# A change to a kernel

A Trainium2 kernel in raw Bass. Each change is traced through the code before it is run; then its result is given, and at the end why.

## The inputs

From the reference program:

~~~python
D_MODEL = 1024
BATCH = 1
SEQ = 256
DEPTH = 2
CHUNK = 64
Q_BLOCK = 128
RMS_EPS = 1e-6
LN_EPS = 1e-5
ROPE_THETA = 500000.0
ROPE_FRACTION = 4
DIFF_HEADS = D_MODEL // 256
DIFF_HEAD_DIM = 64
DIFF_WIDTH = DIFF_HEADS * 2 * DIFF_HEAD_DIM
CONV_CHANNELS = D_MODEL - DIFF_WIDTH
CONV_WIDTH = 31
SSM_CHANNELS = D_MODEL // 4
SSM_GROUP = 16
SSM_GROUPS = SSM_CHANNELS // SSM_GROUP
SSM_STATE = 64
DT_MIN = 1e-3
DT_MAX = 1e-1
MLA_V_DIM = 128
MLA_HEADS = (D_MODEL - SSM_CHANNELS) // MLA_V_DIM
MLA_NOPE_DIM = 128
MLA_ROPE_DIM = 64
MLA_Q_RANK = D_MODEL // 4
MLA_KV_RANK = D_MODEL // 8
MLA_ROPE_THETA = 10000.0
D_FF = -(-8 * D_MODEL // (3 * 256)) * 256
EVEN_IN = 3 * DIFF_WIDTH + 2 * CONV_CHANNELS
ODD_IN = SSM_CHANNELS + MLA_Q_RANK + MLA_KV_RANK + MLA_ROPE_DIM
GRID_W = 64
CTX_LEN = 256
HEAD_DIM = 64
NA_HEADS = 8
NA_WIN_H = 8
NA_WIN_W = 16
GQA_Q_HEADS = 8
GQA_KV_HEADS = 2
GQA_REP = GQA_Q_HEADS // GQA_KV_HEADS
NA_WIDTH = NA_HEADS * HEAD_DIM
EPS = 1e-6
def setup_inputs(seed=0):
    out = dict(first_inputs(seed))
    for name, value in second_inputs(seed + 1).items():
        if name != "x":
            out[name + "_2"] = value
    return out
def setup_inputs(seed=0):
    import zlib
    import numpy as np
    out = dict(_drawn_inputs(seed))
    spreads = {}
    factors = {'l0_mix_post': 2.814,
     'l0_subln': 3.302,
     'l0_conv_ln_g': 3.852,
     'l0_conv_ln_b': 3.678,
     'l0_ffn_pre': 3.1,
     'l0_ffn_post': 4.4,
     'l1_mix_pre': 4.204,
     'l1_mix_post': 5.059,
     'l1_a_re': 8.0,
     'l1_a_im': 2.829,
     'l1_log_dt': 3.027,
     'l1_b_re': 4.218,
     'l1_b_im': 3.778,
     'l1_c_re': 3.853,
     'l1_c_im': 4.103,
     'l1_b_glu': 8.0,
     'l1_q_norm': 8.0,
     'l1_kv_norm': 5.542,
     'l1_ffn_pre': 4.02,
     'l1_ffn_post': 6.093,
     'b_mod_2': 5.56,
     'norm1_2': 8.0,
     'na_rpb_2': 8.0,
     'q_gain_2': 8.0,
     'k_gain_2': 8.0,
     'norm2_2': 5.361,
     'final_norm_2': 2.82}
    for name, (base, spread) in spreads.items():
        noise = np.random.default_rng([zlib.crc32(name.encode()), seed]).standard_normal(out[name].shape)
        drawn = base * np.exp(spread * noise) if base else spread * noise
        out[name] = __import__('jax').numpy.asarray(drawn.astype(out[name].dtype))
    for name, factor in factors.items():
        out[name] = (out[name] * factor).astype(out[name].dtype)
    return out
~~~

## The kernel

This version passes the check below. Parts that the changes do not touch are left out, as marked.

~~~python
from contextlib import ExitStack
import numpy as np
import concourse.bass as bass
from concourse import mybir
F32 = mybir.dt.float32
F32R = mybir.dt.float32r
I32 = mybir.dt.int32
ALU = mybir.AluOpType
ACT = mybir.ActivationFunctionType
AX_X = mybir.AxisListType.X
P = 128
D = 1024
SEQ = 256
TT = SEQ // P
KD = D // P
FF = -(-8 * D // (3 * 256)) * 256
HALF = 1024
RING = 6
LINE = 24
# ... lines 20 to 27 stand in the diff
NEG = -1.0e30
DH, DHEADS, DW = 64, D // 256, D // 2
CONV_C, CONV_W, CONV_T = D // 2, 31, (D // 2) // P
SSM_C, SSM_T, SSM_J = D // 4, (D // 4) // P, 8
MH, MN, MR, MV = 6, 128, 64, 128
HD, NAH, GQH, GKV = 64, 8, 8, 2
RPB_R, RPB_C = 15, 31
CTX, XS = 0, 1
ARENA = 18560
VEC = [("l0_mix_pre", 8), ("l0_ffn_pre", 8), ("l1_mix_pre", 8), ("l1_ffn_pre", 8), ("norm1_0", 8), ("norm1_1", 8),
       ("norm2_0", 8), ("norm2_1", 8), ("q_norm", 2), ("kv_norm", 1), ("dw_w", CONV_T * CONV_W), ("dw_b", CONV_T),
       ("ln_g", CONV_T), ("ln_b", CONV_T), ("b_glu", SSM_T), ("d_skip", SSM_T), ("a_re", SSM_J), ("a_im", SSM_J),
       ("log_dt", SSM_J), ("b_mod", 96), ("c", 16)]
ROW = [("subln", 128), ("lq1", 64), ("lk1", 64), ("lq2", 64), ("lk2", 64), ("q_gain_0", 64), ("k_gain_0", 64),
       ("q_gain_1", 64), ("k_gain_1", 64)]
CON = [("ident", 128), ("colmask", 64), ("cos_a", 16), ("sin_a", 16),
       ("cos_d", 64), ("sin_d", 64), ("cos_x", 64), ("sin_x", 64), ("modsum", 48), ("count", 16)]
def columns(table):
    at, out = 0, {}
    for name, n in table:
        out[name] = (at, at + n)
        at += n
    return out, at
VCOL, NV = columns(VEC)
RCOL, NR = columns(ROW)
CCOL, NC = columns(CON)
def constants():
    f = np.float32
    c = np.zeros((P, NC), f)
    def put(name, a):
        c[:, CCOL[name][0]:CCOL[name][1]] = np.asarray(a, f).reshape(P, -1)
    put("ident", np.eye(P))
    w, u = np.arange(P)[:, None] % 64, np.arange(64)[None, :]
    start = np.clip(w - 8, 0, 48)
    put("colmask", np.where((u >= start) & (u < start + 16), 0.0, NEG))
    strip, half = np.arange(P)[:, None] // 32, np.arange(48)[None, :] // 24
    put("modsum", (np.arange(P)[:, None] % 32 == np.arange(48)[None, :] % 24) & (strip % 2 == half))
    put("count", np.broadcast_to(np.arange(16), (P, 16)))
    def tokens(a):
        return a.reshape(TT, P, -1).transpose(1, 0, 2)
    def angles(rot, theta):
        inv = f(theta) ** (-np.arange(0, rot, 2, dtype=f) / f(rot))
        return np.arange(SEQ, dtype=f)[:, None] * inv[None, :]
    for name, a in (("a", angles(16, 500000.0)), ("d", angles(64, 10000.0))):
        put("cos_" + name, tokens(np.cos(a)))
        put("sin_" + name, tokens(np.sin(a)))
    inv = f(10000.0) ** (-np.arange(0, 32, 2, dtype=f) / f(32))
    t = np.arange(SEQ)
    a = np.concatenate([(t // 64).astype(f)[:, None] * inv, (t % 64).astype(f)[:, None] * inv], -1)
    put("cos_x", tokens(np.cos(a)))
    put("sin_x", tokens(np.sin(a)))
    return c
def lay_out(x):
    f = np.float32
    def cols(a):
# ... lines 83 to 108 left out
    return {
# ... lines 110 to 115 left out
        "x": np.asarray(x["x"]).reshape(SEQ, D), "ctx": np.asarray(x["ctx_2"]).reshape(SEQ, D),
# ... lines 117 to 124 left out
class Plan:
    def __init__(self):
        self.count, self.tiles, self.order, self.first, self.source = 0, {}, [], {}, {}
        self.tile_no, self.evacuated = {}, 0
        self.first_pair, self.pair_no = {}, 0
        self.whole, self.mod_taken, self.mod_end = [], [0, 0], [0, 0]
    def gemm(self, name, w, widths, at=None, pair=None, halves=1, modulated=(), k_groups=None):
        self.order.append(name)
        if pair is not None:
            self.pair_no += (pair - self.pair_no) % 3
        self.first_pair[name] = self.pair_no
        self.pair_no += len(widths)
        self.first[name] = self.count
        tiles, col, rows = [], 0, w.shape[0] // P
        for n, width in enumerate(widths):
            col = at[n] if at else col
            tiles.append((col, width, []))
            col += width
        groups = k_groups or [range(half * rows // halves, (half + 1) * rows // halves) for half in range(halves)]
        for ks in groups:
            for n, (col, width, parts) in enumerate(tiles):
                step = min(rows, {512: 2, 256: 4, 192: 4, 384: 2}[width])
                for k in ks[::step]:
                    self.source[self.count] = (w, k, step, col, width)
                    parts.append((self.count, k, step))
                    self.count += 1
                    if n in modulated:
                        self.modulation_chunk(*modulated[n])
        self.tiles[name] = tiles
        self.tile_no[name] = self.evacuated
        self.evacuated += len(tiles)
    def ffn(self, name, gate, up, down):
        self.order.append(name)
        self.first[name] = self.count
        self.source[name] = (gate, up, down)
        self.count += FF_CH
    def modulation(self, name, l, w, n):
        self.order.append(name)
        self.first[name] = self.count
        for _ in range(n):
            self.modulation_chunk(l, w)
    def modulation_chunk(self, l, w):
        tile, part = divmod(self.mod_taken[l], KD // 2)
        self.source[self.count] = (w, 2 * part, 2, 512 * tile, 512)
        self.whole.append(self.count)
        self.mod_taken[l] += 1
        self.count += 1
        self.mod_end[l] = self.count
    def split(self, end):
        return end - sum(j < end for j in self.whole)
    def end(self, name):
        at = self.order.index(name) + 1
        return self.first[self.order[at]] if at < len(self.order) else self.count
def build(nc, a, out):
    plan = Plan()
# ... lines 180 to 186 stand in the diff
    plan.ffn("ffn0", a["l0_w_gate"], a["l0_w_up"], a["l0_w_down"])
    plan.modulation("mod1_in", 1, w_mod[1], 4)
    plan.gemm("in1", a["l1_w_in"], [512, 192])
    plan.modulation("mod1_lat", 1, w_mod[1], 3)
    each = {n: (1, w_mod[1]) for n in range(3)}
    plan.gemm("uq", a["l1_w_uq"], [384] * 3, modulated=each)
# ... lines 193 to 199 stand in the diff
    plan.ffn("ffn1", a["l1_w_gate"], a["l1_w_up"], a["l1_w_down"])
    for s, l in ((CTX, 0), (XS, 0), (CTX, 1), (XS, 1)):
        n = f"{'cx'[s]}{l}"
        if n == "c1":
            plan.gemm("in_c1", w_in2[l], [512, 512, 256], at=[512, 1024, 2048], pair=2)
            continue
        plan.gemm(f"in_{n}", w_in2[l], [512, 256] + [512] * 7,
                  at=[1536, 2048, 0, 512, 1024, 2304, 2816, 3328, 3840], pair=2)
        plan.gemm(f"pa_{n}", a["w_pa_2"][l], [512] * 2, pair=2)
        plan.gemm(f"pb_{n}", a["w_pb_2"][l], [512] * 2)
        plan.gemm(f"o_{n}", a["w_o_2"][l], [512] * 2)
        f_in = a["w_ffn_in_2"][l]
        plan.ffn(f"ffn_{n}", f_in[:, 0:FF], f_in[:, FF:2 * FF], a["w_ffn_out_2"][l])
    FFNS = [n for n in plan.order if n.startswith("ffn")]
    split_at, n_split = {}, 0
    for n, pairs in (("mix0", 4), ("out0", 4), ("ffn0", 4), ("mix1", 4), ("lat1", 2), ("out1", 1), ("ffn1", 4),
                     ("mix_c0", 4), ("y_c0", 4), ("m_c0", 4), ("ffn_c0", 4), ("mix_x0", 4), ("y_x0", 4), ("m_x0", 4),
                     ("ffn_x0", 4), ("mix_c1", 4), ("mix_x1", 4), ("y_x1", 4), ("m_x1", 4), ("ffn_x1", 4)):
        split_at[n] = n_split
        n_split += pairs
    NORMS = ["mix0", "ffn0", "mix1", "ffn1", "mix_c0", "ffn_c0", "mix_x0", "ffn_x0", "mix_c1", "mix_x1", "ffn_x1"]
    norm_no = {n: i for i, n in enumerate(NORMS)}
    RES = ["out0", "ffn0", "out1", "ffn1", "o_c0", "ffn_c0", "o_x0", "ffn_x0", "o_x1", "ffn_x1"]
    res_no = {n: i for i, n in enumerate(RES)}
    GATED = RES[4:]
    gate_no = {n: i for i, n in enumerate(GATED)}
    AHEAD = {"mix_c0": "ffn1", "mix_x0": "ffn_c0", "mix_c1": "ffn_x0"}
    EARLY = [*AHEAD, "mix_x1"]
    UNDIVIDED = {"mix0": None, "ffn0": "out0", "mix1": "ffn0", "ffn1": "out1"}
    SPREAD = ["ffn_c0", "ffn_x0", "ffn_x1"]
    col_no = {n: i for i, n in enumerate([*UNDIVIDED, *SPREAD])}
    early_no = {n: i for i, n in enumerate(EARLY)}
    x_half_at = {n: TT * i for i, n in enumerate(RES[0:4])}
    late_no = {n: i for i, n in enumerate(LATE_MOD)}
    FIRST_LOWS = 4
    POOL_STATES = 3
    STEPS, PRELUDE, LEAD = NAH + GQH, 5, 2
    FAR_TURNS = {5: ((), (4, 5)), 6: ((6,), ())}
    ATTN = {"mla": 2 * MH, "c0": 2 * (NAH + GQH), "x0": 2 * (NAH + GQH), "x1": 2 * (NAH + GQH)}
    unit_at, n_units = {}, 0
    for n, u in ATTN.items():
        unit_at[n] = n_units
        n_units += u
    head_at = {n: u // 2 for n, u in unit_at.items()}
    y_at = {"mla": 0, "c0": MH, "x0": MH + 8, "x1": MH + 16}
    qt_at = {"c0": 0, "x0": 7, "c1": 14, "x1": 17}
    with ExitStack() as stack:
        def sb(name, shape, dt=F32, st=stack):
            return st.enter_context(nc.sbuf_tensor(name, shape, dt))
        def sem(name):
            return stack.enter_context(nc.semaphore(name))
        ones, avg = sb("ones", [P, P]), sb("avg", [P, P])
        con = sb("con", [P, NC])
        vec = sb("vec", [P, NV])
        row = sb("row", [P, NR])
# ... lines 255 to 262 left out
        X = sb("X", [P, TT, D])
        Y = sb("Y", [P, TT, D])
        xh = sb("xh", [P, KD, SEQ], F32R)
        xl = sb("xl", [P, KD, SEQ], F32R)
        xf = sb("xf", [P, 2, 512])
        gain = sb("gain", [P, D])
# ... lines 269 to 273 left out
        extra = sb("extra", [P, TT * D])
# ... lines 275 to 307 left out
        turns_f = bt[1].rearrange("p a b -> p (a b)")[:, 0:256].rearrange("p (j n) -> p j n", j=SSM_J)
        turns_i = bt[1].rearrange("p a b -> p (a b)")[:, 256:512].rearrange("p (j n) -> p j n", j=SSM_J).bitcast(I32)
        diagonal = [tap_ring[:, i, :] for i in range(16)] + [Y[:, 0, P * i:P * i + P] for i in range(8)] +\
                   [Y[:, 1, P * i:P * i + P] for i in range(8)]
        PE_TAPS = 2 * CONV_W
        used["ff1"] = KEEP + 2 * SSM_J * P
        sg1, h1 = view("ff1", TT, GU_W), view("ff1", TT, GU_W)
        late_raw = {"ffn1": view("ff1", KD, SEQ, at=KEEP + 3456)}
        sums = view("ff1", MOD_BLOCKS, 2, SEQ)
        late_sums = {"ffn1": [sums[:, d] for d in range(MOD_BLOCKS)]}
        used["l1"] = KEEP
        cz = [view("l1", SSM_J, P), view("l1", SSM_J, P)]
        proj_at = used["l1"]
        proj = view("l1", TT, 704)
        q1 = view("l1", TT, MH * (MN + MR))
        v1 = view("l1", TT, MH * MV)
        qnT, knT = view("l1", MH, SEQ), view("l1", MH, SEQ)
        qrT = view("l1", MH // 2, SEQ)
        krT = xf[:, 1, :].rearrange("p (two n) -> p two n", two=2)
        p1 = view("l1", 3, SEQ)
        uT1 = Y[:, :, MH * MN:]
        pT1 = view("l1", 2, 2, SEQ, at=proj_at)
        k1 = Y[:, :, 0:MH * MN]
        qr = xf[:, :, 0:384]
        key_strip = p1.rearrange("p a b -> p (a b)")[:, 2 * SEQ - 64:]
        spun = extra[:, TT * D - 512:]
        scanned = extra[:, TT * D - 1024:TT * D - 512]
        z_cos = extra[:, TT * D - 1536:TT * D - 1024]
        z_sin = view("l1", 512, at=ARENA - 512)
        yv, zv = z_cos, scanned
        wglu = Y[:, 0, 0:512].rearrange("p (k n) -> p k n", k=2)
        gates = view("b2", TT, 2 * D)
        qT, gqT = view("b2", 4, SEQ), view("b2", 4, SEQ)
        p2 = view("b2", 2, 512)
        pT_at = used["b2"]
        pT2 = view("b2", 2, 4, SEQ)
        bias_at = used["b2"]
        bias = view("b2", NAH, 6, 64)
        kT, vv = [None, None], [None, None]
        gkT, gv = [None, None], [None, None]
        for s in (CTX, XS):
            kT[s], vv[s] = view("b2", 4, SEQ), view("b2", TT, 512)
            gkT[s], gv[s] = view("b2", GKV, SEQ), view("b2", TT, P)
        kdup, rspread = xf[:, :, 0:2 * P], xf[:, :, 2 * P:]
        m2 = view("b2", TT, D, at=bias_at)
        early = gates[:, 0, :].rearrange("p (t d) -> p t d", t=TT)
        gain2 = gates[:, 1, 0:D]
        gst_c1 = view("b2", TT, (GQH + GKV) * HD, at=pT_at)
        gst = gates[:, :, 2 * D - (GQH + GKV) * HD:]
        p_slots = [p2[:, 0, :], p2[:, 1, :], gain[:, 0:512], gain[:, 512:]]
        O = Y.rearrange("p t d -> p (t d)")
        rope_x = O[:, TT * D - (GQH + GKV) * HD:]
        sg2, h2 = view("b2", TT, GU_W, at=pT_at), view("b2", TT, GU_W, at=pT_at + TT * GU_W)
        late_raw["ffn_c0"] = view("b2", KD, SEQ, at=2 * TT * D)
        late_sums["ffn_c0"] = [s.rearrange("p (s n) -> p s n", s=2) for s in
                               [p2[:, i, :] for i in range(2)] +
                               [view("b2", 512, at=pT_at + 2 * TT * GU_W + 512 * i) for i in range(2)] +
                               [Y[:, t, 512 * i:512 * i + 512] for t in range(TT) for i in range(2)] +
                               [xf[:, i, :] for i in range(2)]]
        bank = [stack.enter_context(nc.psum_tensor(f"bank{i}", [P, 512], F32)) for i in range(8)]
        scratch, modbank = bank[6], bank[7]
        qk_bank0 = [bank[4], bank[5], bank[0], bank[1]]
        b_bank = [bank[6], bank[0], bank[1], bank[6]]
        lat_bank, ut_bank, drive_bank, state_bank, mla_out = (bank[2], bank[5]), bank[0], [bank[6], bank[4]], bank[5], bank[3]
        accb = [[bank[0], bank[1]], [bank[2], bank[3]]]
        gub, gub0 = bank[4:6], bank[0:2]
        def C_(name):
            return con[:, CCOL[name][0]:CCOL[name][1]]
        def V_(name, k=None):
            s, e = VCOL[name]
            return vec[:, s:e] if k is None else vec[:, s + k:s + k + 1]
        def R_(name):
            return row[:, RCOL[name][0]:RCOL[name][1]]
        ident = C_("ident")
        def qk_banks(name, s):
            keys = [kT[s][:, 0:2, :], kT[s][:, 2:4, :]]
            if name == "c1":
                return list(zip(keys + [gkT[s]], (bank[6], bank[7], bank[6])))
            near = [(dst, bank[6 + b % 2]) for b, dst in enumerate((qT[:, 0:2, :], qT[:, 2:4, :], *keys))]
            return near + [(dst, bank[7]) for dst in (gqT[:, 0:2, :], gqT[:, 2:4, :], gkT[s])]
        def unit_bank(u):
            return bank[(u + 2) % 4]
        def words(t):
            return t.bitcast(F32)
        took = [0]
        def scalars(n):
            took[0] += n
            assert took[0] <= 400
            return small[:, took[0] - n:took[0]]
        zero, eps6, eps5 = scalars(1), scalars(1), scalars(1)
        sumsq, std, rstd, sumsq4, spare = scalars(TT), scalars(TT), scalars(TT), scalars(4), scalars(1)
        back, back_q, root_bias = scalars(TT), scalars(TT), scalars(TT)
        nmax, rsum, rinv, rinv2 = scalars(4), scalars(4), scalars(4), scalars(8)
        rsum2 = scalars(8)
        mx0, sm0, rv0 = scalars(16), scalars(16), scalars(16)
        lamp, lam = scalars(2), scalars(1)
        osq, osd, ors = scalars(8), scalars(8), scalars(8)
        lsq, lsd, lrs = scalars(4), scalars(4), scalars(4)
        gsq, gsd, grs = scalars(20), scalars(20), scalars(20)
        nscale, csilu = scalars(8), scalars(16)
        dt, mag, th, th16, kf, cs, sn, fre, fim, t8a, t8b, den = (scalars(8) for _ in range(12))
        ki = scalars(8).bitcast(I32)
        fgain = arena[:, 0:D]
        con_in, vec_in, row_in, b_in, c_in, glu_in = (sem(n) for n in ("con_in", "vec_in", "row_in", "b_in", "c_in", "glu_in"))
        x_in, ctx_in, gain_in, fgain_in, bias_in = (sem(n) for n in ("x_in", "ctx_in", "gain_in", "fgain_in", "bias_in"))
        root_spread, norm_mid = sem("root_spread"), sem("norm_mid")
        out_stored, x_in1, ident_in, lo_first = sem("out_stored"), sem("x_in1"), sem("ident_in"), sem("lo_first")
        x_half, out_rows, acc_done = sem("x_half"), sem("out_rows"), sem("acc_done")
        tap_set, tap_used, tap_out = sem("tap_set"), sem("tap_used"), sem("tap_out")
        raw_loaded = [sem(f"raw_loaded{i}") for i in range(RING)]
        hi_ready, lo_ready, chunk_used = sem("hi_ready"), sem("lo_ready"), sem("chunk_used")
        const_set = sem("const_set")
        norm_ss, norm_std, norm_xn = sem("norm_ss"), sem("norm_std"), sem("norm_xn")
        norm_tr, norm_col, norm_xt, xt_split = sem("norm_tr"), sem("norm_col"), sem("norm_xt"), sem("xt_split")
        evac, o_rows, res_half = sem("evac"), sem("o_rows"), sem("res_half")
        y_half, res_ss, res_std, res_done = (sem(n) for n in ("y_half", "res_ss", "res_std", "res_done"))
        silu_ready, h_ready, hid_tr, hid_split = sem("silu_ready"), sem("h_ready"), sem("hid_tr"), sem("hid_split")
# ... lines 425 to 428 left out
        mod_loaded, mod_acc, mod_added = [sem("mod_loaded0"), sem("mod_loaded1")], sem("mod_acc"), sem("mod_added")
# ... lines 430 to 452 left out
        def turn_banks(name):
            if name == "ffn0":
                return bank[2:6]
            if name == "ffn1":
                return [bank[4], bank[5], bank[6], bank[2]]
            if name in AHEAD or name.startswith("ffn"):
# ... lines 459 to 471 left out
        def _(sp):
# ... lines 473 to 475 left out
            load_x(slice(0, D // 2), x_in)
# ... lines 477 to 504 left out
            def load_down(slot, down, r):
                for at in (0, D // 2):
                    sp.dma_start(raw[:, slot, at:at + D // 2], down[bass.ds(r, P), at:at + D // 2])\
                      .then_inc(raw_loaded[slot], 16)
            def load_ffn(name, between=None):
# ... lines 510 to 518 left out
                def load_mod(part, col):
                    k = slice(part * KD // 2, (part + 1) * KD // 2)
                    src = w_mod[LATE_MOD[name]][part * D // 2:(part + 1) * D // 2, bass.ds(col, SEQ)]
# ... lines 522 to 537 left out
                if name in LATE_MOD:
                    first_col = 512 * PE_MOD_TILES[LATE_MOD[name]]
# ... lines 540 to 557 left out
            for name in plan.order:
# ... lines 559 to 562 left out
                if name.startswith("ffn"):
                    load_ffn(name, load_ctx if name == "ffn1" else None)
                else:
                    for j in range(plan.first[name], plan.end(name)):
                        load(j)
                        if j == 1:
                            load_x(slice(D // 2, D), x_in1)
                        if j == 3:
                            sp.dma_start(con[:, P:], a["consts"][:, P:]).then_inc(con_in, 16)
                            sp.dma_start(row[:, :], a["rows"].broadcast_to([P, NR])).then_inc(row_in, 16)
                            sp.dma_start(gain[:, :], a["post"][0:1, :].broadcast_to([P, D])).then_inc(gain_in, 16)
            sp.wait_ge(xt_split, n_split)
            sp.dma_start(fgain, a["post"][4:5, :].broadcast_to([P, D])).then_inc(fgain_in, 16)
# ... lines 576 to 590 left out
        def _(pool):
# ... lines 592 to 617 left out
            for name in plan.order:
# ... lines 619 to 622 left out
                if name.startswith("ffn"):
# ... lines 624 to 641 left out
        def _(act):
# ... lines 643 to 654 left out
            def ahead(job):
# ... lines 656 to 666 left out
            def norm_roots(name, src, ready):
                n = norm_no[name]
                prepare_roots()
                for t in range(TT):
# ... lines 671 to 673 left out
                    nc.scalar.activation(xf.rearrange("p a b -> p (a b)"), src[:, t, :], ACT.Square,
                                         accum_out=sumsq[:, t:t + 1]).then_inc(norm_ss, 1)
                    act.wait_ge(norm_ss, TT * n + t + 1)
                    nc.scalar.activation(std[:, t:t + 1], sumsq[:, t:t + 1], ACT.Sqrt, scale=1.0 / D, bias=eps6)\
                      .then_inc(norm_std, 1)
            def gated_roots(name, src):
                n, g = norm_no[name], TT * (gate_no[name] // 2)
                flat = xf.rearrange("p a b -> p (a b)")
# ... lines 682 to 687 left out
                step(nc.scalar.activation(sumsq4[:, 2:4], sumsq4[:, 0:2], ACT.Identity, scale=1.0 / D, bias=eps6))
                hi_until(plan.first[name] + GU_CH + 1)
                settle()
                for t in range(TT):
# ... lines 692 to 695 left out
                    nc.scalar.activation(std[:, t:t + 1], sumsq[:, t:t + 1], ACT.Sqrt, scale=1.0 / D, bias=sumsq4[:, 2 + t:3 + t])\
# ... lines 697 to 714 left out
            def post_square(name, n, t, b):
# ... lines 716 to 718 left out
                nc.scalar.activation(xf[:, 0, :], b[:, :], ACT.Square, accum_out=sumsq4[:, 2 * n + t:2 * n + t + 1]).then_inc(res_ss, 1)
            def post_bias(name):
                act.wait_ge(res_ss, 4 * res_no[name] + TT)
                step(nc.scalar.activation(root_bias, sumsq4[:, 0:TT], ACT.Identity, scale=1.0 / D, bias=eps6))
                settle()
            def post_root(name, t):
                act.wait_ge(res_ss, 4 * res_no[name] + 3 + t)
                nc.scalar.activation(std[:, t:t + 1], sumsq4[:, TT + t:TT + t + 1], ACT.Sqrt, scale=1.0 / D, bias=root_bias[:, t:t + 1])\
                  .then_inc(res_std, 1)
            def load_gain(name, next_gain):
                act.wait_ge(y_half, 4 * res_no[name] + 4)
                act.dma_start(gain[:, :], a["post"][next_gain:next_gain + 1, :].broadcast_to([P, D])).then_inc(gain_in, 16)
# ... lines 731 to 764 left out
            def ffn(name, sg, pieces=(), ahead=lambda: None):
                f, j0 = FFNS.index(name), plan.first[name]
                hi_until(j0 + RING)
                hi_until(j0 + RING + GU_CH)
                if name in UNDIVIDED:
                    backs_ready(name)
                def silu(banks):
                    for t in range(TT):
                        nc.scalar.activation(sg[:, t, :], banks[t][:, 0:GU_W], ACT.Silu,
                                             scale=back[:, t:t + 1] if name in UNDIVIDED else 1.0).then_inc(silu_ready, 1)
                act.wait_ge(chunk_used, j0 + GU_CH)
                silu(gub0)
                j1 = j0 + RING + GU_CH
                act.wait_ge(h_ready, TT * (f * FF_STEPS + 1))
                def loop_step(j1, i):
                    def hi_in_loop(j):
                        s = j % RING
                        act.wait_ge(raw_loaded[s], i * 32 + 32 * (j // RING + 1))
                        act.wait_ge(chunk_used, i * RING + (j - RING + 1))
                        nc.scalar.activation(wh[:, s, :], raw[:, s, :], ACT.Copy).then_inc(hi_ready, 1)
                    for c in range(GU_CH):
                        hi_in_loop(j1 + c)
                    act.wait_ge(chunk_used, i * RING + (j1 + GU_CH - RING))
                    silu(gub)
                    for c in range(GU_CH, RING):
                        hi_in_loop(j1 + c)
                for n, piece in enumerate(pieces):
                    loop_step(j1 + n * RING, 0)
                    piece()
                peeled = len(pieces)
                with act.Fori(0, FF_STEPS - 2 - peeled) as i:
                    loop_step(j1 + peeled * RING, i)
                at[0] = j1 + (FF_STEPS - 2) * RING
                ahead()
                hi_until(j0 + FF_CH)
                act.wait_ge(chunk_used, j0 + FF_CH - 2 * DN_CH)
                silu(gub)
# ... lines 802 to 906 left out
            def undivided_norm(name, gains, next_gain, first):
                hi_until(first + (1 if name == "ffn1" else 2))
# ... lines 909 to 918 left out
            ffn("ffn0", sg1)
# ... lines 920 to 932 left out
            def evac_latent(i):
                act.wait_ge(lat_tr, i + 1)
                for k in ((0, 1), (2,))[i]:
                    nc.scalar.activation(xf[:, k // 2, 256 * (k % 2):256 * (k % 2) + 256],
# ... lines 937 to 1018 left out
            undivided_norm("ffn1", "l1_ffn_pre", 3, plan.first["ffn1"])
            ffn("ffn1", sg1, ahead=lambda: norm_roots("mix_c0", C, lambda t: act.wait_ge(ctx_in, 16)))
            hi_until(plan.end("ffn1") + RING - 2)
# ... lines 1022 to 1038 left out
            def evac_in(name, s):
                n = ("c0", "x0", "c1", "x1").index(name)
                act.wait_ge(g_sq, n + 1)
                nc.scalar.activation(gsd, gsq, ACT.Sqrt, scale=1.0 / HD, bias=eps6).then_inc(g_std, 1)
            def half_block(s, l, ahead=lambda: None):
                name = f"{'cx'[s]}{l}"
                if name == "x1":
                    act.wait_ge(scale_set, norm_no["mix_x1"] - 3)
                    norm_turned("mix_x1", lambda k: nscale[:, k:k + 1], lambda k: mod_col(l, 0, k, s))
                    evac_in("c1", CTX)
                    hi_until(plan.tiles["in_x1"][1][2][0][0] + RING - 1)
                    evac_qk("c1", CTX, 0, 2)
                    hi_until(plan.tiles["in_x1"][1][2][0][0] + RING + 1)
                    evac_qk("c1", CTX, 2, 3)
# ... lines 1053 to 1055 left out
                if name == "c0":
                    act.wait_ge(xt_split, split_at["mix_c0"] + 4)
                    post_ffn("ffn1")
# ... lines 1059 to 1075 left out
                n = ("c0", "x0", "x1").index(name)
                u0 = unit_at[name]
                keys = SEQ if s == CTX else 2 * SEQ
                def exps(u):
# ... lines 1080 to 1083 left out
                    if u >= 8 and u % 4 == 0:
                        act.wait_ge(at_rinv, 2 * MH + 8 * ("c0", "x0", "x1").index(name) + u // 4 - 1)
# ... lines 1086 to 1108 left out
                for t in range(TT):
                    nc.scalar.activation(gates[:, t, :], gates[:, t, :], ACT.Sigmoid).then_inc(gate_sig, 1)
# ... lines 1111 to 1117 left out
                mod_norm(f"ffn_{name}", s, l, 3,
# ... lines 1119 to 1121 left out
                ffn(f"ffn_{name}", sg2, [lambda h=h: load_bias(("c0", "x0").index(name), slice(h, h + 2)) for h in range(0, NAH, 2)]
                    if name != "x1" else [], ahead)
                tail(f"ffn_{name}")
            half_block(CTX, 0, lambda: norm_roots("mix_x0", X, lambda t: residual_done("ffn1", t)))
            half_block(XS, 0, lambda: norm_roots("mix_c1", C, lambda t: residual_done("ffn_c0", t)))
            half_block(CTX, 1)
            half_block(XS, 1)
            prepare_roots()
            def last_square(t, n):
# ... lines 1131 to 1134 left out
                nc.scalar.activation(xf[:, n, :], X[:, t, 512 * n:512 * n + 512], ACT.Square, accum_out=sumsq4[:, m:m + 1]).then_inc(fin_ss, 1)
# ... lines 1136 to 1141 left out
            for t in range(TT):
                last_square(t, 0)
                step(nc.scalar.activation(sumsq[:, t:t + 1], sumsq4[:, 2 * t:2 * t + 1], ACT.Identity, scale=1.0 / D, bias=eps6))
                settle()
                last_square(t, 1)
                nc.scalar.activation(std[:, t:t + 1], sumsq4[:, 2 * t + 1:2 * t + 2], ACT.Sqrt, scale=1.0 / D, bias=sumsq[:, t:t + 1])\
# ... lines 1148 to 1152 left out
        def _(dve):
# ... lines 1154 to 1257 left out
            def ffn(name, sg, h, meanwhile=None, ahead=None):
                f = FFNS.index(name)
                def hidden(banks, i=None):
                    at = lambda n: n * (f * FF_STEPS) if i is None else i * n + n * (f * FF_STEPS + 1)
                    for t in range(TT):
                        dve.wait_ge(silu_ready, at(TT) + (t + 1))
                        if name in UNDIVIDED:
                            v.scalar_tensor_tensor(out=h[:, t, :], in0=banks[t][:, GU_W:], scalar=back[:, t:t + 1], in1=sg[:, t, :],
                                                   op0=ALU.mult, op1=ALU.mult).then_inc(h_ready, 1)
                        else:
                            v.tensor_tensor(h[:, t, :], sg[:, t, :], banks[t][:, GU_W:], ALU.mult).then_inc(h_ready, 1)
                    dve.wait_ge(hid_tr, at(1) + 1)
                    src = scratch[:, :].rearrange("p (a b) -> p a b", a=DN_CH)
                    v.tensor_copy(hh[:, :, :], src).then_inc(hid_split, 1)
                    dve.wait_ge(hid_split, at(2) + 1)
                    v.tensor_tensor(hl[:, :, :], src, words(hh)[:, :, :], ALU.subtract).then_inc(hid_split, 1)
                hidden(gub0)
                if meanwhile:
                    for i in range(FF_STEPS - 1):
                        next(meanwhile, None)
                        if ahead and i == FF_STEPS - 2:
                            ahead()
                        hidden(gub, i)
                    return
                with dve.Fori(0, FF_STEPS - 2) as i:
                    hidden(gub, i)
                if ahead:
                    ahead()
                hidden(gub, FF_STEPS - 2)
# ... lines 1287 to 1539 left out
            def modulation(l):
                dve.wait_ge(chunk_used, plan.mod_end[l])
                v.tensor_copy(mod_rows, modbank[:, 0:SEQ]).then_inc(mod_row, 1)
                dve.wait_ge(mod_tr, l + 1)
                bm = V_("b_mod").rearrange("p (l c n) -> p l c n", l=2, c=4)[:, l]
                for c in range(4):
                    src = modbank[:, 24 * c:24 * c + 24].rearrange("p (n s) -> p n s", s=2)
                    n = slice(0, PE_MOD_TILES[l])
                    v.tensor_tensor(mod[:, l, c, n], src[:, n], spread(bm[:, c].unsqueeze(2), 12, 2)[:, n], ALU.add)\
                     .then_inc(mod_ready, 1)
                dve.wait_ge(mod_ready, 4 * l + 4)
            def mod_blocks(name):
                raw_mod, base = late_raw[name], late_no[name] * MOD_BLOCKS
                for d in range(MOD_BLOCKS):
                    at = 2 * KD * (base + d)
                    for k in range(KD):
                        if k % 4 == 0:
                            dve.wait_ge(mod_loaded[k // 4], 16 * (base + d + 1))
                        for s in range(2):
                            acc = modbank[:, SEQ * s:SEQ * s + SEQ]
                            dst = late_sums[name][d][:, s, :] if k == KD - 1 else acc
                            c = csilu[:, 2 * k + s:2 * k + s + 1]
                            if at + 2 * k + s > 1:
                                dve.wait_ge(mod_acc, at + 2 * k + s - 1)
                            if k == 0:
                                ins = v.tensor_scalar(dst, raw_mod[:, k, :], c, None, ALU.mult)
                            else:
                                ins = v.scalar_tensor_tensor(out=dst, in0=raw_mod[:, k, :], scalar=c, in1=acc, op0=ALU.mult, op1=ALU.add)
                            ins.then_inc(mod_acc, 1)
                    yield
            def rest_of_mod(name):
                l, no = LATE_MOD[name], late_no[name]
                dve.wait_ge(mod_added, no + 1)
                v.tensor_copy(mod_rows, modbank[:, 0:SEQ]).then_inc(mod_row, 1)
                dve.wait_ge(mod_tr, no + 3)
                bm = V_("b_mod").rearrange("p (l c n) -> p l c n", l=2, c=4)[:, l]
                n = slice(PE_MOD_TILES[l], 12)
                for c in range(4):
                    src = modbank[:, 24 * c:24 * c + 24].rearrange("p (n s) -> p n s", s=2)
                    v.tensor_tensor(mod[:, l, c, n], src[:, n], spread(bm[:, c].unsqueeze(2), 12, 2)[:, n], ALU.add)\
                     .then_inc(mod_ready, 1)
                dve.wait_ge(mod_ready, 4 * no + 12)
            post_gemm("out0", "ffn0", "l0_ffn_pre")
            modulation(0)
            ffn("ffn0", sg1, h1, state_tables())
# ... lines 1585 to 1606 left out
            split(0, 2, xf[:, 0, :], xt_split)
# ... lines 1608 to 1653 left out
            split(2, 1, xf[:, 1, 0:256], xt_split)
# ... lines 1655 to 1704 left out
            post_gemm("out1", "ffn1", "l1_ffn_pre")
            modulation(1)
# ... lines 1707 to 1742 left out
            def head_norm(name, s, l, first):
                n = ("c0", "x0", "c1", "x1").index(name)
# ... lines 1745 to 1800 left out
            def early_norm(s, l):
                norm_scale(s, l, 1)
                norm_rows(f"mix_{'cx'[s]}{l}", (C, X)[s])
            def half_block(s, l, last_addition=lambda: None, ahead=None):
# ... lines 1805 to 1849 left out
                n = ("c0", "x0", "x1").index(name)
                u0 = unit_at[name]
                keys = SEQ if s == CTX else 2 * SEQ
# ... lines 1853 to 1876 left out
                    o = O[:, SEQ * c:SEQ * c + SEQ]
                    step(v.tensor_copy(o, bank[6][:, 0:SEQ]))
                    settle()
                    v.tensor_tensor(o, o, bank[6][:, SEQ:], ALU.mult).then_inc(at_y, 1)
                def y_split(pair):
                    dve.wait_ge(at_y, y_at[name] + 2 * pair + 2)
                    dve.wait_ge(chunk_used, plan.tiles[job][PRELUDE + 3][2][pair][0] + 1)
                    split(2 * pair, 2, O[:, 512 * pair:512 * pair + 512], xt_split)
                top(0)
                top(1)
                for i in range(STEPS):
                    if (LEAD + i) % 4 == 0:
                        g = (LEAD + i) // 4 - 1
                        take(job, PRELUDE + g, lambda t, p: v.tensor_copy(gates[:, t, 512 * g:512 * g + 512], p))
                    if i + 1 < STEPS:
                        top(2 * i + 2)
                        top(2 * i + 3)
                    if i >= 2 and i % 2 == 0:
                        output(i // 2 - 1)
                    if i % 2:
                        sums(i // 2)
                    if i >= STEPS - 4 and i != STEPS - 2:
                        y_split((i - STEPS + 5) // 2)
                    next(norm, None)
                output(STEPS // 2 - 1)
                y_split(3)
                dve.wait_ge(gate_sig, TT * (n + 1))
                def gated(branch, i):
                    to, at = ((m2, Y)[branch], D * branch + 512 * i)
                    take(f"{('pa', 'pb')[branch]}_{name}", i,
                         lambda t, p: v.tensor_tensor(to[:, t, 512 * i:512 * i + 512], p, gates[:, t, at:at + 512], ALU.mult))
                def mixed(i):
                    half = slice(512 * i, 512 * i + 512)
                    dve.wait_ge(evac, plan.tile_no[f"pb_{name}"] + i + 1)
                    settle()
                    for t in range(TT):
                        v.tensor_tensor(m2[:, t, half], m2[:, t, half], Y[:, t, half], ALU.add).then_inc(m_ready, 1)
                def m_split(pair):
                    dve.wait_ge(m_ev, 4 * n + pair + 1)
                    k = slice(2 * pair, 2 * pair + 2)
                    src = turn_banks(f"m_{name}")[pair][:, :].rearrange("p (a b) -> p a b", a=2)
                    v.tensor_tensor(xl[:, k, :], src, words(xh)[:, k, :], ALU.subtract).then_inc(xt_split, 1)
                gated(0, 0)
                gated(0, 1)
                gated(1, 0)
                mixed(0)
                gated(1, 1)
                m_split(0)
                mixed(1)
                m_split(1)
                gate_spread(f"o_{name}", gain)
                norm_scale(s, l, 4)
                m_split(2)
                m_split(3)
                dst = (C, X)[s]
# ... lines 1932 to 1941 stand in the diff
            half_block(XS, 1)
            def last_gated(t, n):
                half = slice(512 * n, 512 * n + 512)
                if (t, n) == (1, 1):
                    dve.wait_ge(chunk_used, plan.end("ffn_x1"))
                else:
                    dve.wait_ge(end_done, 2 * t + n + 1)
                step(v.tensor_tensor(accb[n][t][:, :], accb[n][t][:, :], gain2[:, half], ALU.mult))
            def last_addition(t, n):
                half = slice(512 * n, 512 * n + 512)
                v.tensor_tensor(X[:, t, half], accb[n][t][:, :], X[:, t, half], ALU.add).then_inc(fin_half, 1)
            def last_root(t):
                dve.wait_ge(fin_std, t + 1)
                v.reciprocal(rstd[:, t:t + 1], std[:, t:t + 1]).then_inc(fin_root, 1)
                dve.wait_ge(fin_root, t + 1)
            def last_rows(t, n):
                half = slice(512 * n, 512 * n + 512)
                v.scalar_tensor_tensor(out=Y[:, t, half], in0=X[:, t, half], scalar=rstd[:, t:t + 1], in1=fgain[:, half], op0=ALU.mult,
                                       op1=ALU.mult).then_inc(fin, 1)
            dve.wait_ge(gate_set, 2 * gate_no["ffn_x1"] + 2)
            for t in range(TT):
                last_gated(t, 0)
                last_gated(t, 1)
                if t == 1:
                    last_root(0)
                settle()
                last_addition(t, 0)
                last_addition(t, 1)
            dve.wait_ge(fgain_in, 16)
            dve.wait_ge(fin_half, 4)
            last_rows(0, 0)
            last_root(1)
            last_rows(1, 1)
        @block.tensor
        def _(pe):
            mm, tr = nc.tensor.matmul, nc.tensor.transpose
            def chunk_ready(j):
                pe.wait_ge(hi_ready, plan.split(j + 1))
                pe.wait_ge(lo_ready, plan.split(j + 1))
                if j < FIRST_LOWS:
                    pe.wait_ge(lo_first, j + 1)
            def product(dst, x_hi, x_lo, w_hi, w_lo, first, last):
                mm(dst, x_hi, w_hi, start=first, stop=False, skip_group_check=True)
                mm(dst, x_lo, w_hi, start=False, stop=False, skip_group_check=True)
                return mm(dst, x_hi, w_lo, start=False, stop=last, skip_group_check=True)
            def x_ready(name, pairs=4):
                pe.wait_ge(xt_split, split_at[name] + pairs)
            def tile_chunk(name, i, part, shift=0, rows_done=None):
                width, parts = plan.tiles[name][i][1:]
                j, k0, rows = parts[part]
                chunk_ready(j)
                s = j % RING
                by_row = [(r, t) for t in range(TT) for r in range(rows)]
                by_weight = [(r, t) for r in range(rows) for t in range(TT)]
                for r, t in by_row if rows_done else by_weight:
# ... lines 1997 to 2019 left out
            def mod_chunk(j):
# ... lines 2021 to 2024 left out
                for r in range(rows):
                    for half in range(2):
                        k, strip = k0 + r, 32 * (2 * r + half)
                        ins = mm(modbank[strip:strip + 32, 0:SEQ], cw[:, k, c],
                                 raw[:, j % RING, r * width + SEQ * half:r * width + SEQ * half + SEQ],
                                 start=n == 0 and k < 2, stop=n == PE_MOD_TILES[j >= plan.mod_end[0]] - 1 and k >= KD - 2,
# ... lines 2031 to 2035 left out
            def mod_add(name):
                tile0, no = PE_MOD_TILES[LATE_MOD[name]], late_no[name]
# ... lines 2038 to 2057 left out
            def rows_turn(name, pairs=range(4)):
                n = norm_no[name]
                rows = early if name in EARLY else C if name == "ffn_c0" else X
# ... lines 2061 to 2081 left out
                for pair in pairs:
                    if pair == 3 and AHEAD.get(name) in LATE_MOD:
# ... lines 2084 to 2087 left out
            def ffn(name, h, between=lambda: None, ahead=None):
# ... lines 2089 to 2131 left out
                def down(j, i=None, step=0, first=False, last=False):
                    more = 0 if i is None else i * RING
                    split_end = (0 if i is None else i * 2) + 2 * (f * FF_STEPS + step + 1)
                    if last:
# ... lines 2136 to 2151 left out
                        if name in LATE_MOD:
# ... lines 2153 to 2186 left out
                if name in LATE_MOD:
                    mod_add(name)
                if ahead:
                    rows_turn(ahead, (0, 1))
# ... lines 2191 to 2281 left out
            conv(0, 12, "mod0_scores")
# ... lines 2283 to 2286 left out
            conv(12, 24, "mod0_rows")
# ... lines 2288 to 2291 left out
            conv(24, 36, "mod0_turned")
# ... lines 2293 to 2300 left out
            conv(36, PE_TAPS, "mod0_values")
# ... lines 2302 to 2304 left out
            modulate("mod0_outputs")
# ... lines 2306 to 2329 left out
            ffn("ffn0", h1, lambda: mod_turn(0))
# ... lines 2331 to 2441 left out
            for u in range(2 * MH):
                if u + 2 < 2 * MH:
                    mla_scores(u + 2)
                modulate(f"mod1_mla{u}")
# ... lines 2446 to 2475 left out
            ahead_of_norm("mod1_norm", "ffn1")
            ffn("ffn1", h1, lambda: mod_turn(1), "mix_c0")
# ... lines 2478 to 2491 left out
            def half_block(s, l, context_turn=None):
# ... lines 2493 to 2495 left out
                def qk_turn(b):
                    what, half = ([("k", 0), ("k", 1), ("gk", 0)] if name == "c1" else
                                  [("q", 0), ("q", 1), ("k", 0), ("k", 1), ("gq", 0), ("gq", 1), ("gk", 0)])[b]
                    if what in ("gq", "gk"):
                        pe.wait_ge(qkv_ready, ("c0", "x0", "c1", "x1").index(name) + 1)
# ... lines 2501 to 2535 left out
                sets = (CTX,) if s == CTX else (XS, CTX)
# ... lines 2537 to 2567 left out
                def values(c):
# ... lines 2569 to 2572 left out
                    pe.wait_ge(at_rinv, 2 * MH + 8 * ("c0", "x0", "x1").index(name) + c + 1)
# ... lines 2574 to 2613 left out
                n = ("c0", "x0", "x1").index(name)
# ... lines 2615 to 2626 left out
                gate_rows(f"ffn_{name}", s, l, 5)
# ... lines 2628 to 2630 left out
                rows_turn(f"ffn_{name}", (0, 1))
                pe.wait_ge(gate_set, 2 * gate_no[f"ffn_{name}"] + 2)
                rows_turn(f"ffn_{name}", (2, 3))
                root_rows(f"ffn_{name}")
                ffn(f"ffn_{name}", h2, ahead={"c0": "mix_x0", "x0": "mix_c1"}.get(name))
            half_block(CTX, 0)
            half_block(XS, 0)
            half_block(XS, 1, half_block(CTX, 1))
def kernel(**inputs):
# ... lines 2640 to 2645 left out
    out = nc.dram_tensor("out", (SEQ, D), F32, kind="ExternalOutput").ap()
    build(nc, drams, out)
    r = run_bass_kernel_spmd(nc, [{f"in_{n}": v for n, v in arrays.items()}], core_ids=[0])
    return r.results[0]["out"].reshape(1, SEQ, D)
~~~

## The check

Each version is built for the chip and then run in the instruction-level simulator with its race detector on. The run must end, and the outputs must be finite and agree with the reference within bounds. A version can fail by a data race, a semaphore race, a deadlock, NaN or inf, wrong values, a read of memory that it has not written, or a refusal by the build. The simulator fills memory that was never written with NaN and refuses most reads of bytes that still belong to an earlier tile.

## Change 1, to the kernel above

~~~diff
--- before.py
+++ after.py
@@ -20,8 +20,8 @@
 GU_W = 256
 FF_STEPS = FF // GU_W
 GU_CH = KD * 2 * GU_W // HALF
-PE_MOD_TILES = (7, 12)
-LATE_MOD = {"ffn1": 0}
+PE_MOD_TILES = (12, 7)
+LATE_MOD = {"ffn_c0": 1}
 MOD_BLOCKS = 10
 DN_CH = GU_W // P
 FF_CH = FF_STEPS * (GU_CH + DN_CH)
@@ -180,7 +180,7 @@
     w_in2, w_mod = a["w_in_2"], a["w_mod_2"]
     plan.gemm("in0", a["l0_w_in"], [512] * 5, at=[1536, 2048, 0, 512, 1024],
               modulated={n: (0, w_mod[0]) for n in range(1, 5)})
-    for name, n in (("mod0_scores", 1), ("mod0_rows", 2), ("mod0_turned", 1), ("mod0_values", 2), ("mod0_outputs", 2)):
+    for name, n in (("mod0_scores", 6), ("mod0_rows", 6), ("mod0_turned", 6), ("mod0_values", 8), ("mod0_outputs", 2)):
         plan.modulation(name, 0, w_mod[0], n)
     plan.gemm("out0", a["l0_w_out"], [512] * 2, halves=2)
     plan.modulation("mod0_norm", 0, w_mod[0], 4)
@@ -193,7 +193,7 @@
     plan.gemm("ukv", a["l1_w_ukv"], [512] * 3, modulated=each)
     plan.modulation("mod1_rope", 1, w_mod[1], 3)
     for u in range(2 * MH):
-        plan.modulation(f"mod1_mla{u}", 1, w_mod[1], 2)
+        plan.modulation(f"mod1_mla{u}", 1, w_mod[1], u % 3 == 0)
     plan.gemm("out1", a["l1_w_out"], [512] * 2, pair=0, k_groups=[range(2, KD), range(0, 2)], modulated={0: each[0]})
     plan.modulation("mod1_norm", 1, w_mod[1], 4)
     assert plan.mod_taken == [4 * tiles for tiles in PE_MOD_TILES]
@@ -1932,10 +1932,13 @@
                 gate_spread(f"ffn_{name}", gain2)
                 gated_gemm(f"o_{name}", dst)
                 spread_norm(f"ffn_{name}", lambda k: mod[:, l, k % 4, 6 + k // 4, s:s + 1])
-                ffn(f"ffn_{name}", sg2, h2, ahead=ahead)
+                if name == "c0":
+                    ffn("ffn_c0", sg2, h2, mod_blocks("ffn_c0"), ahead)
+                    rest_of_mod("ffn_c0")
+                else:
+                    ffn(f"ffn_{name}", sg2, h2, ahead=ahead)
                 return lambda: gated_ffn(f"ffn_{name}", dst)
-            ffn("ffn1", sg1, h1, mod_blocks("ffn1"), ahead=lambda: early_norm(CTX, 0))
-            rest_of_mod("ffn1")
+            ffn("ffn1", sg1, h1, ahead=lambda: early_norm(CTX, 0))
             add = half_block(CTX, 0, lambda: post("ffn1", accb), lambda: early_norm(XS, 0))
             add = half_block(XS, 0, add, lambda: early_norm(CTX, 1))
             half_block(CTX, 1, add)
~~~

### Trace

1. Hunks in order.
 - `PE_MOD_TILES` (7, 12) -> (12, 7); `LATE_MOD` {"ffn1": 0} -> {"ffn_c0": 1}. This touches the chunk plan, `late_no`, `late_raw`, `late_sums`, `mod_loaded`, `mod_acc`, `mod_added` and bank 7.
 - The mod0 phase counts 1, 2, 1, 2, 2 become 6, 6, 6, 8, 2.
 - `mod1_mla{u}` goes from 2 chunks to `u % 3 == 0`.
 - On the vector engine, `mod_blocks` and `rest_of_mod` move from `ffn1` to `ffn_c0`, with the early norm passed as `ahead`.

2. Do the counts meet the assert? Layer 0: `in0` has four modulated tiles of 4 chunks, 16. The phases give 6+6+6+8+2 = 28, and `mod0_norm` gives 4. The sum is 48 = 4*12. Layer 1: 4 (in) + 3 (lat) + 3 (uq, one chunk per tile) + 3 (ukv) + 3 (rope) + 4 (u = 0, 3, 6, 9) + 4 (out1 tile 0: 3+1) + 4 (norm) = 28 = 4*7. The printed assert holds. `range(True)` and `range(False)` are legal, and an empty phase has `first == end`, so the load loop over it is empty. The body of `modulate` is left out.

3. Does the semaphore arithmetic of the shared path survive? `late_no["ffn_c0"]` is 0. `modulation(0)` brings `mod_ready` to 4 and `modulation(1)` to 8. `rest_of_mod` waits for `4 * no + 12` = 12 and for `mod_tr` at 3. It still comes third on the vector engine, so these values fit.

4. Is layer 1's modulation complete before its first reader? On the vector engine, `norm_scale` for layer 1 first comes through `early_norm(CTX, 1)`, the `ahead` of `half_block(XS, 0)`. `rest_of_mod("ffn_c0")` stands before that. Layer 0 is now complete at `modulation(0)`, with `n = slice(0, 12)`. This closes.

5. Do the late buffers exist, and what lies there? `gates` is `view("b2", TT, 2 * D)`, 4096 columns. `late_raw["ffn_c0"]` begins at 4096 with 8*256 = 2048 columns, which is the room of `qT` and `gqT`, spent once the attention of c0 is over. `p2` is 6144 to 7168, so `pT_at` is 7168. `sg2` takes 7168 to 7680 and `h2` 7680 to 8192. Two sums take 8192 to 9216, ending at `bias_at`, where the four `load_bias` pieces may write. The list has 2 + 2 + 4 + 2 = 10 entries, equal to `MOD_BLOCKS`. Blocks 0 and 1 are in `p2`, 2 and 3 in the arena, 4 to 7 in `Y`, and 8 and 9 in `xf[:, 0, :]` and `xf[:, 1, :]`. The arena parts do not overlap `sg2` or `h2`.

6. When are blocks 8 and 9 written? `FF` is 2816, so `FF_STEPS` is 11. The vector `ffn` runs `hidden(gub0)`, then for i = 0 to 9 `next(meanwhile, None)` and `hidden(gub, i)`. At i = 0 block 0 is made; at i = 5, block 5 in `Y`; at i = 8, block 8; at i = 9, block 9, then `ahead()`. With k = 7, `dst = late_sums[name][d][:, s, :]` writes the sums, so `xf` is written at i = 8 and 9. The printed waits of `mod_blocks` are `mod_loaded` and `mod_acc`, nothing from the scalar engine.

7. Who else uses `xf` then? The scalar engine's `half_block(CTX, 0, lambda: norm_roots("mix_x0", X, ...))` passes this as the `ahead` of its `ffn`. `norm_roots` issues `nc.scalar.activation(xf.rearrange("p a b -> p (a b)"), src[:, t, :], ACT.Square, ...)` for both t, so each one overwrites all 1024 columns of `xf`. It is called after the nine loop steps and before `hi_until(j0 + FF_CH)` and the last `silu(gub)`.

8. Is that write ordered against blocks 8 and 9? Chunk numbers relative to j0: gu0 0-3, gu1 4-7, dn0 8-9, and so on. The nine scalar loop steps run over chunks 10 to 63. In the ninth (four of them peeled for the bias pieces, five in `Fori`), the largest `chunk_used` demanded for chunk 63 is 58. That covers chunks 0 to 57, ending with dn8. dn8 needs the hidden rows of step 8, which the vector engine makes in `hidden(gub, 7)`. Block 8 follows that, ahead of `hidden(gub, 8)`. The scalar `silu` in that step waits for gu9 only (`j0 + 56`). So the scalar engine can reach `ahead` with block 8 not begun. Its `ready` waits for `residual_done("ffn1", t)`, an addition of an earlier feed-forward, which does not cover the blocks.

9. Could the opposite order be given? The sums must also last until the tensor engine reads them. `mod_add(name)` stands after the tensor engine's turn of the last hidden step and before the last two down chunks, and `rest_of_mod` waits for `mod_added` only after the vector `ffn` returns. The scalar `ahead` precedes the last `silu`, which the last hidden step and its down chunks need. A wait for `mod_added` in the left-out lines 671 to 673 would therefore close a cycle, and a wait for blocks 8 and 9 alone would still let the squares overwrite sums not yet read. A load held back until the squares were over could order things, but the load lines 522 to 537 are left out and nothing printed shows such a wait. The Trainium skill's architecture page states that engines are independent and that unsynchronised access to the same memory is a hazard.

10. Was the previous placement exposed too? `late_sums["ffn1"]` are slices of `sums`, a view in the arena, and not of `xf`. The `norm_roots("mix_c0", ...)` dump did not touch them. The conflict comes with the move.

11. The remaining places. Bank 7 as accumulator: block 0 follows `hidden(gub0)`, which waits for `silu_ready`, behind the scalar evacuations of the norm; the feed-forward banks are `gub` (4, 5), `accb` (0 to 3) and `scratch` (6), so none is bank 7. In `rows_turn`, pair 3 of `mix_x0` has its own branch, since `AHEAD["mix_x0"]` is `ffn_c0`, now in `LATE_MOD`; its body is left out. `early` and `gain2` are in `gates`, outside the sums.
 The other phases only carry more or fewer whole chunks; their hand-set `hi_until` limits are partly left out.

12. Weighing: counts, views and layer order close. The fault is the vector engine's writes of blocks 8 and 9 to `xf` beside the scalar engine's square dump to the same `xf`, with no printed wait between them. The same dump also precedes the tensor engine's read, so wrong modulation would follow, but the detector meets the unordered accesses first. A deadlock is the alternative if a left-out wait names `mod_added`. The forecast is a data race on `xf` during `ffn_c0`.

Verdict before the run: it fails with a data race (chance of passing: 10 in 100).

### Result

The version failed with a data race.

~~~text
RaceCondition: Single-core race (core 0)
WRITE(xf) without proper synchronization with prior op WRITE(xf) which is DVE instruction #933, but this WRITE is only synchronized with DVE instructions through #918.
Prior Instruction I-6762 : DVE TensorScalarPtr wait:S[mod_acc]>=141 out=[dt.float32@xf_set:[[1024, 128], [1, 256]]] in=[dt.float32@arena_set+5888:[[18560, 128], [1, 256]], dt.float32@small_set+217:[[400, 128], [1, 1]], dt.float32@bank7_set:[[512, 128], [1, 256]]] op0=AluOpType.mult reverse0=False op1=AluOpType.add reverse1=False apply_transpose=False is_tensor_scalar_addr=False is_scalar_tensor_tensor=True is_tensor_tensor_scan=False negate_second_output=False  update:S[mod_acc]++1
Current Instruction I-3876 : ACT Activation wait:S[norm_ss]>=12 out=[dt.float32@xf_set:[[1024, 128], [1, 1024]], dt.float32@small_set+3:[[400, 128], [1, 1]]] in=[dt.float32@X_set:[[2048, 128], [1, 1024]], 0, 1, 0] func=ActivationFunctionType.Square  update:S[norm_ss]++1
~~~

## Trying a fix

Steps 6 to 8 of the trace found this. DVE #933, waiting on `mod_acc` 141, is block 8, k = 7, s = 0 (128 + 14 - 1), writing `xf`; the ACT Square with `norm_ss` >= 12 is ordered only through #918. Blocks 8 and 9 need room outside `xf`.

~~~diff
--- before.py
+++ after.py
@@ -364,5 +364,5 @@
                                [view("b2", 512, at=pT_at + 2 * TT * GU_W + 512 * i) for i in range(2)] +
                                [Y[:, t, 512 * i:512 * i + 512] for t in range(TT) for i in range(2)] +
-                               [xf[:, i, :] for i in range(2)]]
+                               [gain[:, 512 * i:512 * i + 512] for i in range(2)]]
         bank = [stack.enter_context(nc.psum_tensor(f"bank{i}", [P, 512], F32)) for i in range(8)]
         scratch, modbank = bank[6], bank[7]
~~~

`gain` holds exactly two blocks of 512 columns. Its gate for `o_c0` is consumed by `gated_gemm` earlier on the vector engine, while `gain2` keeps the feed-forward gate, and the next attention writes its `p_slots` only behind tensor work issued after `mod_add`. The squares then share nothing with the sums. The remaining risks are a left-out use of `gain`, and a left-out wait or bank 7 order in pair 3 of `mix_x0` that the race hid. A pass is somewhat more likely than not. Chance of passing: 66 in 100.

The patched version passed the check.

The pass confirms that `gain` can hold blocks 8 and 9 and the check found no second fault behind the race; the patched version was not run on a chip. The patch cures the overlap by moving storage, adds no wait and gives up no part of the change. That the next attention writes `p_slots` only behind tensor work after `mod_add` rested partly on left-out lines.

## Why change 1 failed

The rule, from the code and the Trainium skill's architecture page, is that engines run in parallel and unsynchronised access to the same memory is a hazard. Before the change the sums lay in the arena's `sums`, apart from `xf`, so the square dump needed no order against them. On a chip the dump could destroy sums before the tensor engine adds them (not run).

The trace in hindsight. The trace's forecast was right, and step 8 decided it. Step 9 rested on left-out lines (671 to 673 and 522 to 537), and step 11 left the pair-3 branch of `rows_turn` open. The failing result settles that no left-out wait or load orders block 8 against the dump. It also confirms 5888 as k = 7 of the raw view starting at 4096. The pass of the patched version shows that the pair-3 branch and the moved counts bring no deadlock. Step 12 says too firmly that wrong modulation would follow: by step 8 the squares can also come before block 8 is written, and squares that finish before the sums are written leave them intact. The harm, sums overwritten before the tensor engine's read, was not run; the patched version no longer holds any sum in `xf`.

To carry over. When work moves beside a different phase and its results are placed in a shared scratch buffer, list every access to that buffer by any engine or DMA in the new phase. Each one that conflicts with the results must be ordered, directly or through a chain of waits, before their first write or after their last read.
